# A change to a kernel

A Trainium2 kernel in Tile. Each change is traced through the code before it is run; then its result is given, and at the end why.

## The inputs

From the reference program:

~~~python
D_MODEL = 2048
BATCH = 1
SEQ = 256
DEPTH = 1
D_MIX = D_MODEL
MLSTM_WIDTH = D_MIX // 2
MLSTM_HEADS = 4
MLSTM_HEAD_DIM = MLSTM_WIDTH // MLSTM_HEADS
MLSTM_CHUNK = 128
CONV_WIDTH = 4
S5_WIDTH = D_MIX - MLSTM_WIDTH
S5_GROUP = 16
S5_GROUPS = S5_WIDTH // S5_GROUP
S5_STATE = 64
S5_DT_MIN = 1e-3
S5_DT_MAX = 1e-1
PEER_HEADS = 8
PEER_NKEYS = 128
PEER_EXPERTS = PEER_NKEYS * PEER_NKEYS
PEER_TOPK = 16
PEER_QDIM = 256
PEER_BLOCK = 128
RMS_EPS = 1e-6
N_IN = 4 * MLSTM_WIDTH + 2 * MLSTM_HEADS + S5_WIDTH
HEAD_DIM = 128
SB_HEADS = 6
SB_BLOCK = 128
DIL_GROUPS = ((128, 1), (512, 4), (2048, 16))
DIL_HEADS_PER_GROUP = 2
DIL_HEADS = DIL_HEADS_PER_GROUP * len(DIL_GROUPS)
GLA_HEADS = 4
GLA_DK = 128
GLA_DV = 256
GLA_GATE_RANK = 16
GLA_GATE_TAU = 16.0
GLA_CHUNK = 64
N_BRANCH = 3
D_FF = -(-8 * D_MODEL // (3 * 256)) * 256
N_MOD = 6
EPS = 1e-6
SB_W = SB_HEADS * HEAD_DIM
DIL_W = DIL_HEADS * HEAD_DIM
DIL_OUT_W = DIL_HEADS_PER_GROUP * HEAD_DIM
def setup_inputs(seed=0):
    out = dict(first_inputs(seed))
    for name, value in second_inputs(seed + 1).items():
        if name != "x":
            out[name + "_2"] = value
    return out
def setup_inputs(seed=0):
    import zlib
    import numpy as np
    out = dict(_drawn_inputs(seed))
    spreads = {}
    factors = {'s5_lambda_re': 47.088,
     'norm1_gain_2': 8.0,
     'norm2_gain_2': 8.0,
     'sb_q_gain_2': 34.215,
     'sb_k_gain_2': 30.419,
     'dil_q_gain_2': 8.0,
     'dil_k_gain_2': 8.0,
     'b_gla_a_2': 8.0,
     'gla_out_gain_2': 8.0}
    for name, (base, spread) in spreads.items():
        noise = np.random.default_rng([zlib.crc32(name.encode()), seed]).standard_normal(out[name].shape)
        drawn = base * np.exp(spread * noise) if base else spread * noise
        out[name] = __import__('jax').numpy.asarray(drawn.astype(out[name].dtype))
    for name, factor in factors.items():
        out[name] = (out[name] * factor).astype(out[name].dtype)
    return out
~~~

## The kernel

This version passes the check below. Parts that the changes do not touch are left out, as marked.

~~~python
import math
from contextlib import ExitStack, contextmanager
import numpy as np
import concourse.bass as bass
import concourse.bacc as bacc
import concourse.tile as tile
from concourse import mybir
from concourse.bass_utils import run_bass_kernel_spmd
F32 = mybir.dt.float32
F32R = mybir.dt.float32r
BF16 = mybir.dt.bfloat16
I32 = mybir.dt.int32
# ... lines 13 to 15 left out
OP = mybir.AluOpType
# ... lines 17 to 19 left out
D = 2048
T = 256
KD = D // 128
EPS = 1e-6
NEG = -1e30
RC = 1024
# ... lines 26 to 97 left out
class Kern:
# ... lines 99 to 107 left out
    def add_side(self, gen, q=0):
        self.side[q].append(gen)
# ... lines 110 to 121 left out
    def setup(self):
# ... lines 123 to 125 left out
        self.psG = self.pool("psg", 4, PSUM)
# ... lines 127 to 129 left out
        nc.gpsimd.iota(jp, pattern=[[1, 128]], base=0, channel_multiplier=-1)
        self.ident = c.tile([128, 128], F32, name="ident")
        nc.vector.tensor_scalar(self.ident, jp, 0.0, None, op0=OP.is_equal)
# ... lines 133 to 139 left out
        self.iota = c.tile([128, 128], F32, name="iota")
        nc.gpsimd.iota(self.iota, pattern=[[1, 128]], base=0, channel_multiplier=0,
# ... lines 142 to 145 left out
    def bank(self):
        return self.psS.tile([128, 512], F32, name="b")
# ... lines 148 to 158 left out
    def split(self, r, n):
# ... lines 160 to 163 left out
        nc.scalar.activation(h[:, :n], r, AF.Copy)
        nc.vector.tensor_tensor(l[:, :n], r, h[:, :n].bitcast(F32), op=OP.subtract)
        return h, l
    def gemm(self, wname, widths, KT, xh, xl, cb, steps=1, base=0):
# ... lines 168 to 170 left out
        for i, wn in enumerate(widths):
            P = [self.psG.tile([128, 512], F32, name="g") for _ in range(2)]
            per = RC // wn
            sub = max(1, sc // wn)
            for k0 in range(0, KT, per):
# ... lines 176 to 178 left out
                for j0 in range(0, kn, sub):
                    jn = min(sub, kn - j0)
                    h, l = self.split(r[:, j0 * wn:(j0 + jn) * wn], jn * wn)
                    for j in range(jn):
                        k = k0 + j0 + j
                        hs, ls = h[:, j * wn:(j + 1) * wn], l[:, j * wn:(j + 1) * wn]
                        for tb in range(2):
                            t = slice(tb * 128, tb * 128 + 128)
                            o = P[tb][:, :wn]
                            nc.tensor.matmul(o, xl[:, k, t], hs, start=k == 0, stop=False)
                            nc.tensor.matmul(o, xh[:, k, t], hs, start=False, stop=False)
                            nc.tensor.matmul(o, xh[:, k, t], ls, start=False, stop=k == KT - 1)
# ... lines 191 to 195 left out
        V = self.nc.vector
# ... lines 197 to 203 left out
        V.tensor_tensor(t, r, r, op=OP.mult)
        V.tensor_tensor(t, t, v, op=OP.mult)
        V.tensor_scalar(t, t, -0.5, 1.5, op0=OP.mult, op1=OP.add)
        V.tensor_tensor(r, r, t, op=OP.mult)
        return r
    def transpose4(self, src_aps):
        p = self.bank()
        for i, s in enumerate(src_aps):
            self.nc.tensor.transpose(p[:, i * 128:(i + 1) * 128], s, self.ident)
        return p
    def norm_T(self, X, xh, xl, work, gain, shift=None):
        nc = self.nc
        for tb in range(2):
            sq = work.tile([128, D], F32, name="nsq", bufs=1)
            ss = work.tile([128, 1], F32, name="nss", bufs=2)
            nc.scalar.activation(sq, X[tb], AF.Square, accum_out=ss)
            r = self.rstd(work, ss, D)
            nc.vector.tensor_scalar(sq, X[tb], r, None, op0=OP.mult)
            t = slice(tb * 128, tb * 128 + 128)
            for q in range(4):
                p = self.transpose4([sq[:, (4 * q + i) * 128:(4 * q + i + 1) * 128] for i in range(4)])
                for i in range(4):
# ... lines 226 to 228 left out
                    if shift is None:
                        nc.scalar.activation(xh[:, k, t], pi, AF.Copy, scale=g)
                        nc.vector.scalar_tensor_tensor(xl[:, k, t], pi, g, xh[:, k, t].bitcast(F32),
                                                       op0=OP.mult, op1=OP.subtract)
                    else:
# ... lines 234 to 236 left out
                        nc.scalar.activation(xh[:, k, t], v, AF.Copy)
                        nc.vector.tensor_tensor(xl[:, k, t], v, xh[:, k, t].bitcast(F32), op=OP.subtract)
# ... lines 239 to 248 left out
        V = nc.vector
        dt, mag, th = sm(), sm(), sm()
        nc.scalar.activation(dt, ldt, AF.Exp)
        V.tensor_tensor(mag, lre, dt, op=OP.mult)
        V.tensor_tensor(th, lim, dt, op=OP.mult)
# ... lines 254 to 257 left out
        V.tensor_scalar(k, k, MAGIC, None, op0=OP.subtract)
# ... lines 259 to 261 left out
        for cc in (c1, c2, c3):
# ... lines 263 to 274 left out
        V.tensor_tensor(ar, mag, cs, op=OP.mult)
        V.tensor_tensor(ai, mag, sn, op=OP.mult)
        den, t1, t2, fr, fi, am = sm(), sm(), sm(), sm(), sm(), sm()
        V.tensor_tensor(den, lre, lre, op=OP.mult)
        V.tensor_tensor(t1, lim, lim, op=OP.mult)
        V.tensor_tensor(den, den, t1, op=OP.add)
        V.reciprocal(den, den)
        V.tensor_scalar(am, ar, 1.0, None, op0=OP.subtract)
        yield
        V.tensor_tensor(t1, am, lre, op=OP.mult)
        V.tensor_tensor(t2, ai, lim, op=OP.mult)
        V.tensor_tensor(t1, t1, t2, op=OP.add)
        V.tensor_tensor(fr, t1, den, op=OP.mult)
        V.tensor_tensor(t1, ai, lre, op=OP.mult)
        V.tensor_tensor(t2, am, lim, op=OP.mult)
        V.tensor_tensor(t1, t1, t2, op=OP.subtract)
        V.tensor_tensor(fi, t1, den, op=OP.mult)
# ... lines 292 to 320 left out
    def s5_half(self, p, s, uT=None):
        nc, V, q5 = self.nc, self.nc.vector, self.s5
        pw = q5["pw"]
        ms = slice(16 * s, 16 * s + 16)
# ... lines 325 to 327 left out
        def cmul(dst_r, dst_i, xr, xi, yr, yi):
            bc = lambda z: z[:, :, None].to_broadcast([128, 16, 16])
            V.tensor_tensor(tA, bc(xr), yr, op=OP.mult)
            V.tensor_tensor(tB, bc(xi), yi, op=OP.mult)
            V.tensor_tensor(dst_r, tA, tB, op=OP.subtract)
            yield
            V.tensor_tensor(tA, bc(xr), yi, op=OP.mult)
            V.tensor_tensor(tB, bc(xi), yr, op=OP.mult)
# ... lines 336 to 342 left out
        if s == 0:
            self.dm = p.tile([128, 16], F32, name="s5dm")
            V.tensor_scalar(self.dm, self.jp[:, :16], -112.0, None, op0=OP.is_equal)
        for hf in range(2):
            pr = slice(hf * 64, hf * 64 + 64)
            b = self.bank()
            for n4 in range(4):
                for gr in range(4):
                    m = (4 * s + n4) * 4 + gr
                    o = b[gr * 32:gr * 32 + 32, n4 * 128:(n4 + 1) * 128]
                    for r in range(2):
                        nc.tensor.matmul(o, cpad[pr, r, m, :], GB[pr, r, m - 16 * s].rearrange("p j h -> p (j h)"),
                                         start=r == 0, stop=r == 1, skip_group_check=True,
                                         tile_position=(hf * 64, gr * 32))
            KS = p.tile([128, 4, 128], F32, name="s5ks", bufs=1)
            nc.scalar.activation(KS.rearrange("p a b -> p (a b)"), b, AF.Copy)
# ... lines 359 to 364 left out
            V.tensor_tensor(dr, dr, self.dm[:, None, :].to_broadcast([128, 16, 16]), op=OP.mult)
# ... lines 366 to 380 left out
        for q in (2 * s, 2 * s + 1):
            b = self.bank()
            bv = b.rearrange("p (mq r hf x) -> p mq r hf x", mq=2, r=2, hf=2)
            for mq2 in range(2):
                mq = 2 * q + mq2
                gt = p.tile([128, 4, 2, 128], F32, name="s5g1", bufs=1)
                for r in range(2):
                    pt = self.transpose4([GB[:, r, mq * 4 + gr - 16 * s].rearrange("p j h -> p (j h)")
                                          for gr in range(4)])
                    nc.scalar.activation(gt[:, :, r], pt.rearrange("p (a b) -> p a b", a=4), AF.Copy)
                yield
                for hf in range(2):
                    for gr in range(4):
                        g = hf * 32 + mq * 4 + gr
                        nc.tensor.matmul(bv[gr * 32:gr * 32 + 32, mq2, :, hf, :], U[:, g, :],
                                         gt[:, gr, :, hf * 64:hf * 64 + 64], start=True, stop=True,
                                         skip_group_check=True, tile_position=(0, gr * 32))
                yield
            VS = p.tile([128, 2, 2, 2, 64], F32, name="s5vs", bufs=1)
            nc.scalar.activation(VS.rearrange("p a r h x -> p (a r h x)"), b, AF.Copy)
            b = self.transpose4([VS[:, a, r].rearrange("p h x -> p (h x)") for a in range(2) for r in range(2)])
            bv = b.rearrange("p (a r g c) -> p a r g c", a=2, r=2, g=4)
            for a in range(2):
                mq = 2 * q + a
                for r in range(2):
                    V.tensor_copy(Vt[:, :, r, mq * 4:mq * 4 + 4].rearrange("p c g -> p g c"), bv[:, a, r])
            yield
    def s5_main(self, p, ys):
        nc, V = self.nc, self.nc.vector
        U, Vt = self.U, self.Vt
        pw, cr, ci = self.s5["pw"], self.s5["cr"], self.s5["ci"]
        E = nc.gpsimd
        G2s = {}
        def make_g2(s):
            ms = slice(16 * s, 16 * s + 16)
# ... lines 416 to 418 left out
            bc = lambda z: z[:, ms, None].to_broadcast([128, 16, 16])
            for i in range(8):
                xr, xi = pw[:, i, 0], pw[:, i, 1]
                E.tensor_tensor(tA, bc(xr), cr[:, ms], op=OP.mult)
                E.tensor_tensor(tB, bc(xi), ci[:, ms], op=OP.mult)
                E.tensor_tensor(G2[:, 0, :, i, :], tA, tB, op=OP.subtract)
                E.tensor_tensor(tA, bc(xr), ci[:, ms], op=OP.mult)
                E.tensor_tensor(tB, bc(xi), cr[:, ms], op=OP.mult)
                E.tensor_tensor(tA, tA, tB, op=OP.add)
                E.tensor_scalar(G2[:, 1, :, i, :], tA, -1.0, 0.0, op0=OP.mult, op1=OP.add)
# ... lines 429 to 441 left out
        for s in range(2):
# ... lines 443 to 445 left out
            for hf in range(2):
                q = hf * 2 + s
                b = self.bank()
                t0 = p.tile([128, 8, 16, 16], F32, name="s5t0", bufs=1)
                for j in range(8):
                    nc.gpsimd.dma_start(t0[j * 16:(j + 1) * 16], self.Kd[:, 7 - j:15 - j, q * 256:(q + 1) * 256]
                                        .rearrange("h s (g o) -> h s g o", o=16))
                yield
                for n4 in range(4):
                    mq = s * 4 + n4
                    for gr in range(4):
                        g = hf * 32 + mq * 4 + gr
                        o = b[gr * 32:gr * 32 + 32, n4 * 128:(n4 + 1) * 128]
                        nc.tensor.matmul(o, U[:, g, :], t0[:, :, n4 * 4 + gr, :], start=n4 == 0, stop=False,
                                         skip_group_check=True, tile_position=(0, gr * 32))
                pr = slice(hf * 64, hf * 64 + 64)
                for n4 in range(4):
                    for gr in range(4):
                        m = (s * 4 + n4) * 4 + gr
                        o = b[gr * 32:gr * 32 + 32, n4 * 128:(n4 + 1) * 128]
                        for r in range(2):
                            nc.tensor.matmul(o, S[pr, :, r, m], G2[pr, r, m - 16 * s].rearrange("p i o -> p (i o)"),
                                             start=False, stop=r == 1, skip_group_check=True,
                                             tile_position=(hf * 64, gr * 32))
                h4 = hf * 8 + s * 4
                nc.scalar.activation(YS[:, h4:h4 + 4].rearrange("p a b -> p (a b)"), b, AF.Copy)
                yield
        yg = p.tile([128, 64, 32], F32, name="s5a")
        for q in range(4):
            b = self.transpose4([YS[:, q * 4 + i] for i in range(4)])
            nc.scalar.activation(yg[:, q * 16:(q + 1) * 16, :].rearrange("p g c -> p (g c)"), b, AF.Gelu)
# ... lines 477 to 486 left out
        for gt in range(8):
            b = self.bank()
            for s in range(2):
                nc.tensor.matmul(b[:, s * 256:(s + 1) * 256], glu[:, gt, s, :], yT[:, gt].rearrange("p i c -> p (i c)"),
                                 start=s == 0, stop=s == 1, skip_group_check=True)
# ... lines 492 to 496 left out
    def mlstm_gates(self, p, gt):
        nc, V = self.nc, self.nc.vector
# ... lines 499 to 504 left out
        V.tensor_scalar(lf, x, 0.0, None, op0=OP.min)
        V.tensor_tensor(lf, lf, e, op=OP.subtract)
        b = self.bank()
        lff = lf.rearrange("p a b -> p (a b)")
        nc.tensor.matmul(b[:, 0:8], self.tri, lff, start=True, stop=False, skip_group_check=True)
        nc.tensor.matmul(b[:, 8:16], self.ones, lff, start=False, stop=True, skip_group_check=True)
# ... lines 511 to 516 left out
        for c in range(2):
            pt = self.transpose4([r[:, c, h:h + 1].to_broadcast([128, 128]) for h in range(4)])
            rr = p.tile([128, 512], F32, name=f"mg_row{c}")
            nc.scalar.activation(rr, pt, AF.Copy)
# ... lines 521 to 524 left out
        V.tensor_scalar(mu, mu, 0.0, None, op0=OP.max)
# ... lines 526 to 532 left out
        V.tensor_scalar(cm, self.jp, 0.0, NEG, op0=OP.is_gt, op1=OP.mult)
        self.cm = cm
        yield
    def mlstm_head(self, p, h, qT, kT, V1, hm):
        nc, V = self.nc, self.nc.vector
# ... lines 538 to 544 left out
        for i in range(2):
            b = self.bank()
            nc.tensor.matmul(b[:, :257], kw[:, i * 128:(i + 1) * 128], V1[:, 0, hh], start=True, stop=True)
            nc.scalar.activation(C0[:, i], b[:, :257], AF.Copy)
        yield
        for c in range(2):
            t = slice(c * 128, c * 128 + 128)
# ... lines 552 to 568 left out
            b = self.bank()
# ... lines 570 to 575 left out
            nc.scalar.activation(wt, pt[:, :128], AF.Copy)
            b = self.bank()
            nc.tensor.matmul(b[:, :257], wt, V1[:, c, hh], start=True, stop=True)
            num = p.tile([128, 257], F32, name="ml_num", bufs=2)
            if c:
                b2 = self.bank()
                for i in range(2):
                    nc.tensor.matmul(b2[:, :257], qh[i][:, t], C0[:, i], start=i == 0, stop=i == 1)
                nc.scalar.activation(num, b2[:, :257], AF.Copy, scale=si)
                V.tensor_tensor(num, num, b[:, :257], op=OP.add)
            else:
                nc.scalar.activation(num, b[:, :257], AF.Copy)
# ... lines 588 to 593 left out
            nc.scalar.activation(sq, num[:, :256], AF.Square, accum_out=ss)
# ... lines 595 to 597 left out
    def phase_a(self):
        nc, V, A = self.nc, self.nc.vector, self.A
        with ExitStack() as ex:
            xh = self.act.tile([128, KD, T], F32R, name="xh")
            xl = self.act.tile([128, KD, T], F32R, name="xl")
            with self.tc.tile_pool(name="pa0", bufs=1) as p0:
# ... lines 604 to 608 left out
                self.norm_T(X, xh, xl, p0, self.vecs[:, 0:16])
# ... lines 610 to 616 left out
            self.add_side(self.s5_params(s5))
            def cb_u(i, P):
                ntr = 4 if i == 0 else 2
                g0 = (0, 4, 6)[i]
                for tb in range(2):
                    s = mp.tile([128, 512], F32, name="ev", bufs=2)
                    nc.scalar.activation(s[:, :ntr * 128], P[tb][:, :ntr * 128], AF.Copy)
# ... lines 624 to 628 left out
            off = self.gemm("w_in", W_IN_TILES[:3], KD, xh, xl, cb_u, steps=1)
            self.dump("d_uT", uT.rearrange("p g j c -> p (g j c)"))
            self.add_side(self.s5_half(s5, 0, uT))
            self.add_side(self.s5_half(s5, 1))
            self.add_side(self.s5_main(s5, ys))
            self.add_side(self.mlstm_gates(mp, gt), 1)
# ... lines 635 to 638 left out
            def cb(i, P):
                half, kind = divmod(i, 4)
                if kind == 3:
# ... lines 642 to 644 left out
                    return self.add_side(fin(half, og), 1)
                if kind == 2:
                    V1 = mp.tile([128, 2, 2, 257], F32, name="V1")
                    nc.gpsimd.memset(V1[:, :, :, 256:257], 1.0)
                    for tb in range(2):
                        nc.scalar.activation(V1[:, tb, :, 0:256], P[tb].rearrange("p (h e) -> p h e", h=2), AF.Copy)
                    for h in range(2):
                        self.add_side(self.mlstm_head(mp, half * 2 + h, cur[0], cur[1], V1, hm), 1)
                    return
                y4 = cur[kind] = mp.tile([128, 4, T], F32, name=("qT", "kT")[kind])
                for tb in range(2):
                    s = mp.tile([128, 512], F32, name="ev", bufs=2)
                    nc.scalar.activation(s, P[tb], AF.Copy)
# ... lines 658 to 673 left out
            self.gemm("w_in", W_IN_TILES[3:], KD, xh, xl, cb, steps=2, base=off)
# ... lines 675 to 677 left out
            mix_h = self.act.tile([128, KD, T], F32R, name="xh")
            mix_l = self.act.tile([128, KD, T], F32R, name="xl")
            nc.scalar.activation(mix_h[:, 8:16], ys, AF.Copy)
            V.tensor_tensor(mix_l[:, 8:16], ys, mix_h[:, 8:16].bitcast(F32), op=OP.subtract)
            for q in range(2):
                for tb in range(2):
                    z = hm[tb][:, q * 512:(q + 1) * 512]
                    b = self.transpose4([z[:, n * 128:(n + 1) * 128] for n in range(4)])
                    t = slice(tb * 128, tb * 128 + 128)
                    for n in range(4):
# ... lines 688 to 690 left out
                        nc.scalar.activation(mix_h[:, k, t], bn, AF.Copy, scale=g)
# ... lines 692 to 695 left out
        nc, V, A = self.nc, self.nc.vector, self.A
        for tb in range(2):
# ... lines 698 to 705 left out
    def ada(self, z, j0, j1):
        nc = self.nc
        cr, jk = z[:, 0], z[:, 1, 0:RC]
# ... lines 709 to 711 left out
        for j in range(j0, j1):
            nb, hf = divmod(j, 2)
            r = self.raw(w[nb * 128:(nb + 1) * 128, hf * RC:(hf + 1) * RC], RC)
            nc.vector.scalar_tensor_tensor(jk, r, 1.0, cr[:, hf * RC:(hf + 1) * RC], op0=OP.mult, op1=OP.mult,
                                           accum_out=self.macc[:, j:j + 1])
            yield
    def peer_scores(self, p, xh, xl):
        nc, V, A = self.nc, self.nc.vector, self.A
        sk = p.tile([128, 2, 128], F32, name="sk")
        nc.sync.dma_start(sk.rearrange("p a b -> p (a b)"), A["subk"])
        v16, i16 = self.v16, self.i16
        def topk(sc, tb, hp):
            v, ix = v16[:, tb, hp], i16[:, tb, hp]
# ... lines 725 to 734 left out
        def cb(i, P):
            for tb in range(2):
                s = p.tile([128, 512], F32, name="pev", bufs=2)
                nc.scalar.activation(s, P[tb], AF.Copy)
                b = self.transpose4([s[:, n * 128:(n + 1) * 128] for n in range(4)])
                qt = p.tile([128, 512], F32, name="pqt", bufs=2)
                nc.scalar.activation(qt, b, AF.Copy)
                b = self.bank()
                for n in range(4):
                    nc.tensor.matmul(b[:, n * 128:(n + 1) * 128], qt[:, n * 128:(n + 1) * 128], sk[:, n % 2],
                                     start=n == 0, stop=n == 3, skip_group_check=True)
                sc = p.tile([128, 512], F32, name="psc", bufs=3)
                nc.scalar.activation(sc, b, AF.Copy)
                self.add_side(tops(i, tb, sc))
        self.gemm("wq", [512] * 4, KD, xh, xl, cb)
    def peer_choose(self, ws):
        nc, V = self.nc, self.nc.vector
        i1T, i2T, wT = self.i1T, self.i2T, self.wT
# ... lines 753 to 762 left out
        for tb in range(2):
            vv = self.v16[:, tb].rearrange("p (h s) k -> p s h k", s=2)
            fi = w(2, 8, 16)
            for s in range(2):
                V.tensor_copy(fi[:, s], self.i16[:, tb].rearrange("p (h s) k -> p s h k", s=2)[:, s])
# ... lines 768 to 770 left out
            for i0, ni, nj in self.CAND:
                for dst, src in ((cs, vv), (ce, fi)):
                    V.tensor_tensor(dst[:, :, o:o + ni * nj].rearrange("p h (i j) -> p h i j", i=ni),
                                    src[:, 0, :, i0:i0 + ni, None].to_broadcast([128, 8, ni, nj]),
                                    src[:, 1, :, None, 0:nj].to_broadcast([128, 8, ni, nj]), op=OP.add)
# ... lines 776 to 790 left out
            for h in range(8):
                oh = w(16, 50)
                V.tensor_tensor(oh, self.iota[:, None, 0:50].to_broadcast([128, 16, 50]),
                                pf[:, h, :, None].to_broadcast([128, 16, 50]), op=OP.is_equal)
                V.tensor_tensor(oh, oh, ce[:, h, None, :].to_broadcast([128, 16, 50]), op=OP.mult)
                V.tensor_reduce(te[:, h], oh, axis=AX.X, op=OP.add)
                if h % 2:
                    off[0] -= 1600
                yield
            ei = w(2, 128).bitcast(I32)
            V.tensor_copy(ei[:, 0], te.rearrange("p h k -> p (h k)"))
            V.tensor_scalar(ei[:, 1], ei[:, 0], 127, None, op0=OP.bitwise_and)
            V.tensor_scalar(ei[:, 0], ei[:, 0], 7, None, op0=OP.logical_shift_right)
            ef = w(2, 128)
            V.tensor_copy(ef, ei)
            mx = w(8)
            V.tensor_copy(mx, tv[:, :, 0])
            V.tensor_tensor(tv, tv, mx[:, :, None].to_broadcast([128, 8, 16]), op=OP.subtract)
            nc.scalar.activation(tv, tv, AF.Exp)
            V.tensor_reduce(mx, tv, axis=AX.X, op=OP.add)
            V.reciprocal(mx, mx)
            V.tensor_tensor(tv, tv, mx[:, :, None].to_broadcast([128, 8, 16]), op=OP.mult)
            yield
            b = self.transpose4([ef[:, 0], ef[:, 1], tv.rearrange("p h k -> p (h k)")])
            t = slice(tb * 128, tb * 128 + 128)
            for n, d in enumerate((i1T, i2T, wT)):
                nc.scalar.activation(d[:, t], b[:, n * 128:(n + 1) * 128], AF.Copy)
            yield
# ... lines 819 to 883 stand in the diff
             for tb in range(2)]
        v = self.A["peer_v"]
        sc = self.stp[1]
        for i2 in range(128):
            w = p.tile([128, 2, T], F32R, name="uev", bufs=2)
            src = AT[:, i2 // 64, :, i2 % 64]
            nc.scalar.activation(w[:, 0], src, AF.Copy)
            V.tensor_tensor(w[:, 1], src, w[:, 0].bitcast(F32), op=OP.subtract)
            for hf in range(D // RC):
                r = self.raw(bass.AP(tensor=v.tensor, offset=v.offset + i2 * D + hf * RC,
                                     ap=[[128 * D, 128], [1, RC]]), RC)
                for s0 in range(0, RC, sc):
                    h, l = self.split(r[:, s0:s0 + sc], sc)
                    for n2 in range(sc // 512):
                        hs, ls = h[:, n2 * 512:(n2 + 1) * 512], l[:, n2 * 512:(n2 + 1) * 512]
                        n = (hf * RC + s0) // 512 + n2
                        for tb in range(2):
                            o = P[tb][n]
                            t = slice(tb * 128, tb * 128 + 128)
                            nc.tensor.matmul(o, w[:, 1, t], hs, start=i2 == 0, stop=False)
                            nc.tensor.matmul(o, w[:, 0, t], hs, start=False, stop=False)
                            nc.tensor.matmul(o, w[:, 0, t], ls, start=False, stop=i2 == 127)
                self.step(steps)
        self.drain()
        return P
    def phase_b(self, pa_out):
        nc, V, A = self.nc, self.nc.vector, self.A
        tp = self.tc.tile_pool
        with tp(name="pb", bufs=1) as p:
            self.i1T, self.i2T, self.wT = (p.tile([128, T], F32, name=f"p{n}T") for n in range(3))
            self.v16 = p.tile([128, 2, 16, 16], F32, name="v16")
            self.i16 = p.tile([128, 2, 16, 16], U32, name="i16")
            with tp(name="px", bufs=1) as px, self.stream(4, 1024, 2):
                X = [px.tile([128, D], F32, name=f"X{tb}") for tb in range(2)]
                if pa_out is not None:
                    self.add_side(self.ada(px.tile([128, 2, D], F32, name="adaw"), 0, 60), 1)
                    self.mixer_out(X, *pa_out)
                else:
                    for tb in range(2):
                        nc.sync.dma_start(X[tb], A["h1"][tb * 128:(tb + 1) * 128])
                        nc.gpsimd.dma_start(self.h1d[tb * 128:(tb + 1) * 128], X[tb])
                    self.add_side(self.ada(px.tile([128, 2, D], F32, name="adaw"), 0, 60), 1)
                xh = self.act.tile([128, KD, T], F32R, name="xh")
                xl = self.act.tile([128, KD, T], F32R, name="xl")
                self.norm_T(X, xh, xl, px, self.vecs[:, 16:32])
                self.peer_scores(px, xh, xl)
                self.drain()
# ... lines 931 to 941 stand in the diff
                for tb in range(2):
                    nc.gpsimd.dma_start(h1[:, tb], self.h1d[tb * 128:(tb + 1) * 128])
                for tb in range(2):
                    for n in range(4):
                        z = h1[:, tb, n * 512:(n + 1) * 512]
                        V.tensor_tensor(z, z, P[tb][n], op=OP.add)
        def final_norm(p):
            X = []
            fg = self.act.tile([128, 2, D], F32, name="xl")
            nc.gpsimd.dma_start(fg[:, 0], A["fg_row"])
            for tb in range(2):
                x = p.tile([128, D], F32, name=f"X{tb}")
                ss = p.tile([128, 1], F32, name="fss", bufs=2)
                nc.scalar.activation(fg[:, 1], h1[:, tb], AF.Square, accum_out=ss)
                r = self.rstd(p, ss, D, "frs")
                V.scalar_tensor_tensor(x, h1[:, tb], r, fg[:, 0], op0=OP.mult, op1=OP.mult)
                X.append(x)
            return X
        return final_norm
    def modulation(self):
        nc, V = self.nc, self.nc.vector
        p = self.xp
        v2 = self.v2 = p.tile([128, 32 + 96 + 6], F32, name="vecs2")
        nc.gpsimd.dma_start(v2, self.A["vecs2"])
# ... lines 966 to 976 left out
    def gate_row(self, p, i):
        g = p.tile([128, D], F32, name="grow")
        for q in range(4):
            b = self.transpose4([self.mod[3 * i + 2][:, 4 * q + n:4 * q + n + 1].to_broadcast([128, 128])
                                 for n in range(4)])
            self.nc.scalar.activation(g[:, q * 512:(q + 1) * 512], b, AF.Copy)
        return g
    def masks(self, p):
        nc, V = self.nc, self.nc.vector
# ... lines 986 to 991 left out
        V.tensor_scalar(self.tris, jp, 0.0, None, op0=OP.is_lt)
# ... lines 993 to 1022 left out
        nc.gpsimd.iota(ii, pattern=[[1, 128]], base=0, channel_multiplier=0)
        jj = p.tile([128, 128], I32, name="w1", bufs=2)
        nc.gpsimd.iota(jj, pattern=[[0, 128]], base=0, channel_multiplier=1)
        V.tensor_tensor(ii, ii, jj, op=OP.bitwise_xor)
# ... lines 1027 to 1029 left out
        V.tensor_scalar(m2, jp, 0.0, 1000.0, op0=OP.is_lt, op1=OP.mult)
        V.tensor_tensor(xf, xf, m2, op=OP.add)
# ... lines 1032 to 1040 left out
    def headnorm(self, p, s, n):
        nc, V = self.nc, self.nc.vector
# ... lines 1043 to 1048 left out
        V.tensor_tensor(sv, sv, r[:, :, None].to_broadcast([128, n, 128]), op=OP.mult)
    def sb_head(self, p, h):
        nc, V = self.nc, self.nc.vector
        q, k = self.sbqk[:, h], self.sbqk[:, 6 + h]
        b = self.bank()
        nc.tensor.matmul(b[:, 0:256], k[:, 0:128], q, start=True, stop=False, skip_group_check=True)
        nc.tensor.matmul(b[:, 256:384], k[:, 128:256], q[:, 128:256], start=False, stop=True, skip_group_check=True)
# ... lines 1056 to 1058 left out
        nc.scalar.activation(z, b[:, :384], AF.Copy, scale=128.0 ** -0.5)
# ... lines 1060 to 1063 left out
        V.scalar_tensor_tensor(lb, z, 0.0, e, op0=OP.min, op1=OP.subtract)
        V.tensor_tensor(z, lb, z, op=OP.subtract)
        V.tensor_tensor(z, z, self.sbm, op=OP.mult)
        b = self.bank()
        nc.tensor.matmul(b[:, 0:256], self.tris, z[:, 0:256], start=True, stop=False, skip_group_check=True)
        nc.tensor.matmul(b[:, 128:256], self.ones, z[:, 256:384], start=False, stop=False, skip_group_check=True)
        nc.tensor.matmul(b[:, 256:384], self.tris, z[:, 256:384], start=False, stop=True, skip_group_check=True)
# ... lines 1071 to 1073 left out
        V.tensor_tensor(lb, lb, self.sbm, op=OP.mult)
        v = self.vsb
        b = self.bank()
        vs = lambda tb: v[:, tb, h * 128:(h + 1) * 128]
        nc.tensor.matmul(b[:, 0:256], vs(0), lb[:, 0:256], start=True, stop=False, skip_group_check=True)
        nc.tensor.matmul(b[:, 128:256], vs(1), lb[:, 256:384], start=False, stop=True, skip_group_check=True)
        self.put_ob(h, slice(0, 256), b[:, 0:256])
        yield
    def put_ob(self, k, t, src, scale=None):
        nc, V = self.nc, self.nc.vector
        h, l = self.obh[:, k, t], self.obl[:, k, t]
        if scale is None:
            nc.scalar.activation(h, src, AF.Copy)
            V.tensor_tensor(l, src, h.bitcast(F32), op=OP.subtract)
        else:
            nc.scalar.activation(h, src, AF.Copy, scale=scale)
            V.scalar_tensor_tensor(l, src, scale, h.bitcast(F32), op0=OP.mult, op1=OP.subtract)
    def dil_pair(self, p, hh):
        nc, V = self.nc, self.nc.vector
        E, sm = [], p.tile([128, 3, 2], F32, name="dsm")
        e3 = [p.tile([128, 2, 384], F32, name=f"w{i}", bufs=2) for i in range(3)]
        lse = p.tile([128, 3, 2], F32, name="dlse")
        for g in range(3):
            hd = 2 * g + hh
            q, k = self.dqk[:, hd], self.dqk[:, 6 + hd]
            b = self.bank()
            nc.tensor.matmul(b[:, 0:128], q[:, 0:128], k[:, 0:128], start=True, stop=False, skip_group_check=True)
            nc.tensor.matmul(b[:, 128:384], q[:, 128:256], k, start=False, stop=True, skip_group_check=True)
# ... lines 1102 to 1104 left out
            for tb, s in enumerate((slice(0, 128), slice(128, 384))):
# ... lines 1106 to 1108 left out
            for tb, s in enumerate((slice(0, 128), slice(128, 384))):
                nc.scalar.activation(e[:, s], e[:, s], AF.Exp, bias=nm[:, tb:tb + 1], accum_out=sm[:, g, tb:tb + 1])
            nc.scalar.activation(lse[:, g], sm[:, g], AF.Ln)
            V.tensor_tensor(lse[:, g], lse[:, g], m, op=OP.add)
            E.append(e)
# ... lines 1114 to 1117 left out
        V.tensor_tensor(lse, lse, m[:, None, :].to_broadcast([128, 3, 2]), op=OP.subtract)
# ... lines 1119 to 1121 left out
        V.tensor_tensor(sm, sm, m[:, None, :].to_broadcast([128, 3, 2]), op=OP.mult)
        V.reciprocal(sm, sm)
        V.tensor_tensor(sm, sm, lse, op=OP.mult)
        yield
        pts = []
        for g in range(3):
            e = E[g]
            for tb, s in enumerate((slice(0, 128), slice(128, 384))):
# ... lines 1130 to 1132 left out
            nc.scalar.activation(pt, b[:, :384], AF.Copy)
            pts.append(pt)
            yield
        o = self.bank()
        for g in range(3):
            vs = lambda tb: self.vdil[:, tb, (2 * g + hh) * 128:(2 * g + hh + 1) * 128]
            nc.tensor.matmul(o[:, 0:256], vs(0), pts[g][:, 0:256], start=g == 0, stop=False, skip_group_check=True)
            nc.tensor.matmul(o[:, 128:256], vs(1), pts[g][:, 256:384], start=False, stop=g == 2, skip_group_check=True)
        self.put_ob(6 + hh, slice(0, 256), o[:, 0:256])
        yield
    def gla(self, p, aT):
        nc, V, E = self.nc, self.nc.vector, self.nc.gpsimd
        wa = p.tile([16, 512], F32, name="T5")
        nc.gpsimd.dma_start(wa, self.A["w_gla_a"])
# ... lines 1147 to 1149 left out
        for tb in range(2):
            b = self.bank()
            nc.tensor.matmul(b, aT[:, tb * 128:(tb + 1) * 128], wa, start=True, stop=True)
# ... lines 1153 to 1161 left out
            b = self.bank()
            for h in range(4):
                nc.tensor.matmul(b[:, h * 128:(h + 1) * 128], x[:, h * 128:(h + 1) * 128], self.tri64,
                                 start=h == 0, stop=h == 3, skip_group_check=True)
            nc.scalar.activation(C[:, :, tb * 128:(tb + 1) * 128], b.rearrange("p (h t) -> p h t", h=4), AF.Copy)
# ... lines 1167 to 1169 left out
        caus = self.tri[:, None, :].to_broadcast([128, 4, 128])
        def pairs(blocks, qe, ke, mask):
            for bi, (jb, ib) in blocks:
                b = self.bank()
                for h in range(4):
                    nc.tensor.matmul(b[:, h * 128:(h + 1) * 128], ke[:, h, jb * 128:(jb + 1) * 128],
                                     qe[:, h, ib * 128:(ib + 1) * 128], start=h == 0, stop=h == 3,
                                     skip_group_check=True)
                bv = b.rearrange("p (h i) -> p h i", h=4)
                if mask is None:
                    nc.scalar.activation(SC[:, bi], bv, AF.Copy)
                elif mask is caus:
                    V.tensor_tensor(SC[:, bi], bv, caus, op=OP.mult)
                else:
                    V.copy_predicated(SC[:, bi], mask[:, None, :].to_broadcast([128, 4, 128]), bv)
        diag = ((0, (0, 0)), (1, (1, 1)))
        C4 = C.rearrange("p h (n c) -> p h n c", c=64)
        for lv in (7, 6, 5, 4, 3, 2, 1, 0):
# ... lines 1188 to 1190 left out
            if lv < 6:
                hb = 2 ** lv
                for h in range(4):
                    cv = C[:, h].rearrange("p (n c) -> p n c", c=2 * hb)
                    V.tensor_tensor(Dt[:, h].rearrange("p (n c) -> p n c", c=2 * hb), cv,
                                    cv[:, :, hb - 1:hb].to_broadcast([128, T // (2 * hb), 2 * hb]), op=OP.subtract)
                V.scalar_tensor_tensor(Dt, Dt, -1.0, Dt, op0=OP.mult, op1=OP.min)
            else:
                D4 = Dt.rearrange("p h (n c) -> p h n c", c=64)
                last = lambda n: C4[:, :, n, 63:64].to_broadcast([128, 4, 64])
# ... lines 1201 to 1213 left out
            E.tensor_tensor(ke, k, Dt, op=OP.mult)
# ... lines 1215 to 1223 left out
        for h in range(4):
            for ib in range(2):
                b = self.bank()
# ... lines 1227 to 1233 left out
                nc.scalar.activation(sq, b[:, :256], AF.Square, accum_out=ss)
# ... lines 1235 to 1237 left out
    def gla_out(self, half, rg):
        nc, V = self.nc, self.nc.vector
        for tb in range(2):
# ... lines 1241 to 1243 left out
            for n in range(4):
                self.put_ob(8 + half * 4 + n, slice(tb * 128, tb * 128 + 128), b[:, n * 128:(n + 1) * 128],
                            self.v2[:, 132 + n % 2:133 + n % 2])
            yield
    def phase_c(self, get_x):
        nc, V, A = self.nc, self.nc.vector, self.A
# ... lines 1250 to 1253 left out
        with self.stream(4, 1024, 2), ExitStack() as ex2:
            with tp(name="pn", bufs=1) as pn:
# ... lines 1256 to 1258 left out
                xh = self.act.tile([128, KD, T], F32R, name="xh")
                xl = self.act.tile([128, KD, T], F32R, name="xl")
                self.norm_T(X, xh, xl, pn, self.gain[0], self.mod[0])
            with ExitStack() as ex:
# ... lines 1263 to 1271 left out
                def heads(P, n, dst, h0, gains):
                    for tb in range(2):
                        s = w.tile([128, 512], F32, name="pev", bufs=2)
                        nc.scalar.activation(s[:, :n * 128], P[tb][:, :n * 128], AF.Copy)
                        self.headnorm(w, s[:, :n * 128], n)
                        b = self.transpose4([s[:, i * 128:(i + 1) * 128] for i in range(n)])
                        for i in range(n):
                            nc.scalar.activation(dst[:, h0 + i, tb * 128:(tb + 1) * 128], b[:, i * 128:(i + 1) * 128],
                                                 AF.Copy, scale=gains(h0 + i))
                sbg = lambda h: self.v2[:, 128 + h // 6:129 + h // 6]
                dlg = lambda h: self.v2[:, 130 + h // 6:131 + h // 6]
                def qk_cols(P, c0, n, h0, scale):
                    for tb in range(2):
                        s = w.tile([128, 512], F32, name="pev", bufs=2)
                        nc.scalar.activation(s[:, :n * 128], P[tb][:, c0:c0 + n * 128], AF.Copy, scale=scale)
# ... lines 1287 to 1289 left out
                def cb(i, P):
                    if i == 0:
                        for tb in range(2):
                            s = w.tile([128, 16], F32, name="pga", bufs=2)
                            V.tensor_copy(s, P[tb][:, 0:16])
                            b = self.bank()
# ... lines 1296 to 1302 left out
                    elif i < 5:
                        for tb in range(2):
                            nc.scalar.activation(self.vgla[:, tb, (i - 3) * 512:(i - 2) * 512], P[tb], AF.Copy)
                        if i == 4:
                            self.add_side(self.gla(w, aT))
# ... lines 1308 to 1312 left out
                    elif i < 10:
                        wd = 512 if i == 8 else 256
                        for tb in range(2):
                            nc.scalar.activation(self.vsb[:, tb, (i - 8) * 512:(i - 8) * 512 + wd], P[tb][:, :wd], AF.Copy)
                        for h in (range(4), range(4, 6))[i - 8]:
                            self.add_side(self.sb_head(w, h))
# ... lines 1319 to 1323 left out
                    elif i < 15:
                        wd = 512 if i == 13 else 256
                        for tb in range(2):
                            nc.scalar.activation(self.vdil[:, tb, (i - 13) * 512:(i - 13) * 512 + wd], P[tb][:, :wd],
                                                 AF.Copy)
                        if i == 14:
                            for hh in range(2):
                                self.add_side(self.dil_pair(w, hh))
                    else:
# ... lines 1333 to 1337 left out
                        self.add_side(self.gla_out(i - 15, rg))
                self.gemm("w_in_2", W2_TILES, KD, xh, xl, cb)
# ... lines 1340 to 1342 left out
                for n in range(4):
# ... lines 1344 to 1347 left out
                    self.gemm("w_gates", [512] * 3, KD, xh, xl, cb_g, base=n * 3 * D * 512)
# ... lines 1349 to 1364 left out
                yh = self.act.tile([128, KD, T], F32R, name="xh")
                yl = self.act.tile([128, KD, T], F32R, name="xl")
                for n in range(4):
                    for tb in range(2):
                        t = slice(tb * 128, tb * 128 + 128)
                        b = self.transpose4([yb[n // 2][:, n % 2 * 2 + tb, i * 128:(i + 1) * 128] for i in range(4)])
                        bv = b.rearrange("p (k t) -> p k t", k=4)
                        nc.scalar.activation(yh[:, 4 * n:4 * n + 4, t], bv, AF.Copy)
                        V.tensor_tensor(yl[:, 4 * n:4 * n + 4, t], bv, yh[:, 4 * n:4 * n + 4, t].bitcast(F32),
# ... lines 1374 to 1378 left out
            with tp(name="po", bufs=1) as p:
                gr = self.gate_row(p, 0)
                def cb_o(i, P):
                    for tb in range(2):
                        s = slice(i * 512, (i + 1) * 512)
# ... lines 1384 to 1387 left out
                xh = self.act.tile([128, KD, T], F32R, name="xh")
                xl = self.act.tile([128, KD, T], F32R, name="xl")
                self.norm_T(X, xh, xl, p, self.gain[1], self.mod[3])
                for tb in range(2):
                    self.dump(f"d_x{tb}", X[tb])
            with tp(name="pf", bufs=1) as p:
                fh = p.tile([128, FT, T], F32R, name="fh")
                fl = p.tile([128, FT, T], F32R, name="fl")
                def cb_f(i, P):
                    for tb in range(2):
                        t = slice(tb * 128, tb * 128 + 128)
# ... lines 1399 to 1402 left out
                        bv = b[:, :256].rearrange("p (k t) -> p k t", k=2)
                        h = fh[:, 2 * i:2 * i + 2, t]
                        nc.scalar.activation(h, bv, AF.Copy)
                        V.tensor_tensor(fl[:, 2 * i:2 * i + 2, t], bv, h.bitcast(F32), op=OP.subtract)
                self.gemm("w_ffn_in", [512] * 22, KD, xh, xl, cb_f)
                gr = self.gate_row(p, 1)
                def cb_z(i, P):
                    for tb in range(2):
                        s = slice(i * 512, (i + 1) * 512)
# ... lines 1412 to 1416 left out
def build(tc, A, phases="abc"):
    with ExitStack() as ctx:
# ... lines 1419 to 1426 left out
        if phases == "a":
            with tc.tile_pool(name="px", bufs=1) as px, k.stream(4, 1024, 2):
# ... lines 1429 to 1432 left out
        else:
            with k.stream(4, 1024, 2):
                for _ in k.ada(k.act.tile([128, 2, D], F32, name="xl"), 0, 192):
# ... lines 1436 to 1459 left out
~~~

## The check

Each version is built for the chip and then run in the instruction-level simulator with its race detector on. The run must end, and the outputs must be finite and agree with the reference within bounds. A version can fail by a data race, a semaphore race, a deadlock, NaN or inf, wrong values, a read of memory that it has not written, or a refusal by the build. The simulator fills memory that was never written with NaN and refuses most reads of bytes that still belong to an earlier tile. Tile gives a tile its slot at its first write; tiles of one tag take their slots in the order in which the code first writes them, while other ready work may be reordered; a deadlock over slots is found when the kernel is built.

## Change 1, to the kernel above

~~~diff
--- before.py
+++ after.py
@@ -819,65 +819,53 @@
         assert off[0] <= 16384
     def peer_u(self, p, AT, xh, xl):
         nc, V = self.nc, self.nc.vector
+        self.udone = self.gdone = 0
         def cb(i, P):
             for tb in range(2):
                 s = p.tile([128, 512], F32, name="uev", bufs=2)
-                nc.scalar.activation(s, P[tb], AF.Copy)
+                nc.scalar.activation(s, P[tb], AF.Gelu)
                 b = self.transpose4([s[:, n * 128:(n + 1) * 128] for n in range(4)])
                 q, i4 = divmod(i, 16)
-                V.tensor_copy(AT[:, q, tb * 128:(tb + 1) * 128, 4 * i4:4 * i4 + 4].rearrange("p t i -> p i t"),
-                              b.rearrange("p (i t) -> p i t", i=4))
+                bv = b.rearrange("p (i t) -> p i t", i=4)
+                z = AT[:, q, tb * 128:(tb + 1) * 128, 4 * i4:4 * i4 + 4].rearrange("p t i -> p i t")
+                g = min(max(self.gdone - tb * 128, 0), 128)
+                if g:
+                    V.tensor_tensor(z[:, :, :g], z[:, :, :g], bv[:, :, :g], op=OP.mult)
+                if g < 128:
+                    V.tensor_copy(z[:, :, g:], bv[:, :, g:])
+            self.udone = i + 1
         self.gemm("peer_u", [512] * 32, KD, xh, xl, cb)
         self.drain()
-    def peer_weights(self, AT):
-        nc, V = self.nc, self.nc.vector
-        NB = 16
-        wa = self.act.tile([128, 32, 128], F32, name="xh")
-        wb = self.act.tile([128, 32, 128], F32, name="xl")
-        act = wb[:, 24:26].rearrange("p a b -> p (a b)")
-        jk = wb[:, 26:28]
-        n1, n2, n3 = [0], [0], [0]
-        o1s = {}
-        def select(b0):
-            for t0 in range(b0, b0 + NB, 4):
-                o1 = wa[:, n1[0] * 4:n1[0] * 4 + 4]
-                n1[0] = (n1[0] + 1) % 8
-                o1s[t0] = o1
-                for t in range(4):
-                    V.tensor_scalar(o1[:, t], self.iota, self.i1T[:, t0 + t:t0 + t + 1], None, op0=OP.is_equal)
-                b = self.transpose4([o1[:, t] for t in range(4)])
-                ot = wb[:, n2[0] * 4:n2[0] * 4 + 4]
-                n2[0] = (n2[0] + 1) % 3
-                nc.scalar.activation(ot.rearrange("p a b -> p (a b)"), b, AF.Copy)
-                b = self.psG.tile([128, 512], F32, name="g")
-                for t in range(4):
-                    nc.tensor.matmul(b[:, t * 128:(t + 1) * 128].rearrange("p (q i) -> p q i", q=2),
-                                     ot[:, t], AT[:, :, t0 + t, :], start=t == 0, stop=t == 3, skip_group_check=True)
-                for t in range(4):
-                    V.scalar_tensor_tensor(jk[:, t % 2], self.iota, self.i2T[:, t0 + t:t0 + t + 1],
-                                           b[:, t * 128:(t + 1) * 128],
-                                           op0=OP.is_equal, op1=OP.mult, accum_out=act[:, t0 + t:t0 + t + 1])
-            a = act[:, b0:b0 + NB]
-            nc.scalar.activation(a, a, AF.Gelu)
-            V.tensor_tensor(a, a, self.wT[:, b0:b0 + NB], op=OP.mult)
-        def put(b0):
-            for t0 in range(b0, b0 + NB, 4):
-                o1 = o1s.pop(t0)
-                b = self.psG.tile([128, 512], F32, name="g")
-                for t in range(4):
-                    o2 = wb[:, 12 + n3[0]]
-                    n3[0] = (n3[0] + 1) % 12
-                    V.tensor_scalar(o2, self.iota, self.i2T[:, t0 + t:t0 + t + 1], act[:, t0 + t:t0 + t + 1],
-                                    op0=OP.is_equal, op1=OP.mult)
-                    nc.tensor.matmul(b[:, t * 128:(t + 1) * 128], o1[:, t], o2,
-                                     start=t == 0, stop=t == 3, skip_group_check=True)
-                nc.scalar.activation(AT[:, :, t0:t0 + 4].rearrange("p q t i -> p t q i"),
-                                     b.rearrange("p (t q i) -> p t q i", t=4, q=2), AF.Copy)
-        for b0 in range(0, T, NB):
-            select(b0)
-            if b0:
-                put(b0 - NB)
-        put(T - NB)
+    def peer_gates(self, AT):
+        nc, V, E = self.nc, self.nc.vector, self.nc.gpsimd
+        O1 = self.v16.rearrange("p a b c -> p (a b c)").rearrange("p (n t i) -> p n t i", n=2, t=2)
+        O2 = self.i16.rearrange("p a b c -> p (a b c)").bitcast(F32).rearrange("p (n t i) -> p n t i", n=2, t=2)
+        io = self.iota[:, None, :].to_broadcast([128, 2, 128])
+        for t0 in range(0, T, 4):
+            b = self.bank()
+            for n in range(2):
+                t = slice(t0 + 2 * n, t0 + 2 * n + 2)
+                bc = lambda z: z[:, t, None].to_broadcast([128, 2, 128])
+                E.tensor_tensor(O1[:, n], io, bc(self.i1T), op=OP.is_equal)
+                E.tensor_tensor(O2[:, n], io, bc(self.i2T), op=OP.is_equal)
+                E.tensor_tensor(O2[:, n], O2[:, n], bc(self.wT), op=OP.mult)
+            yield
+            for n in range(2):
+                for m in range(2):
+                    o = 2 * n + m
+                    nc.tensor.matmul(b[:, o * 128:(o + 1) * 128], O1[:, n, m], O2[:, n, m],
+                                     start=o == 0, stop=o == 3, skip_group_check=True)
+            bv = b.rearrange("p (t q i) -> p q t i", t=4, q=2)
+            yield
+            for q in range(2):
+                c = min(max(4 * self.udone - 64 * q, 0), 64)
+                z = AT[:, q, t0:t0 + 4, :]
+                if c:
+                    V.tensor_tensor(z[:, :, :c], z[:, :, :c], bv[:, q, :, :c], op=OP.mult)
+                if c < 64:
+                    nc.scalar.activation(z[:, :, c:], bv[:, q, :, c:], AF.Copy)
+            self.gdone = t0 + 4
+            yield
     def peer_v(self, p, AT, steps=1):
         nc, V = self.nc, self.nc.vector
         P = [[(self.psG if n < 2 else self.psS).tile([128, 512], F32, name="g" if n < 2 else "b") for n in range(4)]
@@ -931,11 +919,11 @@
             with tp(name="pu", bufs=1) as pu, self.stream(4, 512, 3):
                 AT = pu.tile([128, 2, T, 64], F32, name="AT")
                 self.add_side(self.peer_choose(AT[:, 1].rearrange("p a b -> p (a b)")))
+                self.add_side(self.peer_gates(AT))
                 self.peer_u(pu, AT, xh, xl)
                 for n, z in enumerate((self.i1T, self.i2T, self.wT)):
                     self.dump(f"d_p{n}", z)
                 self.dump("d_AT", AT.rearrange("p a b c -> p (a b c)"))
-                self.peer_weights(AT)
                 self.add_side(self.ada(self.act.tile([128, 2, D], F32, name="xl"), 60, 192), 1)
                 P = self.peer_v(pu, AT, steps=1)
                 h1 = self.act.tile([128, 2, D], F32, name="xh")
~~~

### Trace

1. The diff, in order.
 - `peer_u`: adds the Python counters `self.udone` and `self.gdone`. The copy out of `P[tb]` becomes Gelu. The write into `AT` splits at column `g` into a multiply and a copy.
 - `peer_weights` is removed, with its `act` tiles "xh" and "xl", its psG tiles "g" and its scratch views.
 - `peer_gates` is a new generator. O1 lies over `v16`, O2 over `i16`, it takes one psS bank per four tokens, runs Pool operations, four matmuls and two evacuations into `AT`.
 - `phase_b`: `add_side(self.peer_gates(AT))` follows the side of `peer_choose`, and the call of `peer_weights` is gone.

2. Algebra. Let token t have 128 picks, each with (i1, i2, w). The old code selected u[i1, i2], took Gelu, multiplied by w and scattered with `o1`, `o2`. The result is the sum over picks of w·gelu(u) at (i1, i2). The new result is gelu(u)[i1, i2] times the sum of w over picks at that cell. Two heads that pick one expert give the same sum either way. Cells with no pick get zero times a finite Gelu. The two forms are equal apart from rounding.

3. Layout. The old select contracted `ot` (i1 on partitions) with `AT[:, :, t, :]`, so the partition of `AT` is i1 and (q, i) is i2. The new matmul has lhsT `O1[:, n, m]` = [pick, i1] and rhs `O2[:, n, m]` = [pick, i2], so its output is [i1, i2]. Column block o = 2n+m holds token t0+o. `"p (t q i) -> p q t i"` with t=4, q=2 gives i=64, and 4·2·64 = 512. `bv[:, q, :, :c]` is [128, 4, c], like `z[:, :, :c]`.

4. Do the views fit? `v16` is [128,2,16,16] F32, 512 elements, and n·t·i = 2·2·128 = 512. `i16` has 512 U32 words, and the bitcast keeps 4 bytes. `z[:, t, None]` is [128,2,1] and broadcasts to [128,2,128]; the iota view does the same. `bc` is called in the same trip that binds `t`, so no late closure value is read.

5. Are the operands legal? Pool reads `iota`, `i1T`, `i2T`, `wT`, O2 and writes O1, O2, all SBUF. The Trainium skill's PSUM page bars GpSimd only from PSUM. Both VectorE multiplies take one PSUM input (`bv`) and one SBUF input, within the limit of one that the same page states. The outputs are F32 in SBUF. Whether the builder accepts `is_equal` in a Pool `tensor_tensor` is not shown by any printed line; the passing code shows mult, subtract and add there. This stays as a small residue. O2 is written by one Pool instruction and read by the next on the same partitions, so each Q7 core sees its own writes, and Tile adds its waits too.

6. Who still needs `v16` and `i16`? `peer_scores` fills them, and `self.drain()` ends that. `peer_choose` reads both for tb=0 and tb=1. The gates start after it if side queue 0 runs its generators one after another. The body of the stepping code is left out; `s5_params`, `s5_half`, `s5_main` are put on one queue and each needs the former's results, so the passing kernel rests on that order. After `peer_choose` no printed line reads either tile. The write-after-read against its last copy is within Tile's tracking, because the tile is the same.

7. The scratch of `peer_choose` is `AT[:, 1]`. Could a new write hit it early? Gates write it only after `peer_choose` has ended. `cb` writes q=1 from i=16. Each i has KT/per = 16/2 = 8 k-trips, so if a step goes with each trip, at least 128 steps come before then. `peer_choose` has at least 10 printed yields per tb plus some unseen ones, likely far below 128. That margin is unchanged by the diff.

8. Split bookkeeping, first trips. Suppose `peer_choose` ends when `udone`=4. Gates at t0=0: q=0 has c=16, so columns 0..15 are multiplied and 16..63 copied; q=1 has c=0, all copied. `gdone`=4. No yield lies between reading `udone`, the writes and `gdone`. Then `cb(4)`: q=0, i4=4, columns 16..19. tb=0 has g=4: tokens 0..3 hold gates and are multiplied, 4..127 are copied. tb=1 has g=max(4-128,0)=0, all copied. `udone`=5.

9. Middle trip. With `gdone`=132 and i=20: q=1, i4=4, columns 16..19. tb=0 has g=128, so the branch `if g < 128` is skipped. tb=1 has g=4: multiply tokens 128..131, copy the rest. The gates for t0=132 with `udone`=21: q=0 has c=64 and no copy; q=1 has c=84-64=20, so 0..19 are multiplied. Columns 16..19 of token 132 were copied by `cb(20)`, because 132 ≥ its `gdone`. Each cell gets one copy and then one multiply.

10. Last trip. After i=31, `udone`=32 gives c=64 for both q. `self.drain()` runs whatever is then left of the gates, up to t0=252, `gdone`=256. Every cell is written before `peer_v` reads `AT`. If the gates end early, `cb` has g=128 for both tb, which also holds. Both counters are set at the head of `peer_u`, before the gemm can step the generator.

11. PSUM. Does the bank `b` taken before two yields block others? Its slot comes at its first write, the matmul o=0 after the first yield. It is held over the second yield while `cb` may use psS banks one at a time. `peer_v` takes four tiles "b" from psS at once, so at least four slots exist. Each transpose in `cb` is evacuated before the next is written, so two banks at most are pending. No cycle arises. `peer_v` first writes its tiles after the drain.

12. Accumulation flags in `b`: start at o=0 clears the bits of the whole bank, and o=1..3 then overwrite disjoint columns with the bits clear. All four come from one uninterrupted stretch of trace. Could o=2 run before o=0? Its Pool inputs are made later than those of o=0, and Tile tracks the bank. Evacuations by ScalarE (`z[:, :, c:]`) and VectorE (`z[:, :, :c]`) read one bank; the Trainium skill's PSUM page names that a collision if simultaneous, and Tile's bank tracking serializes two engines on one tensor's bank.

13. Reuse of O1[:, n] at the next t0: Pool must wait for the matmuls of the previous t0, a plain write-after-read on one tile. `cb` writes to `AT` and gates writes to `AT` overlap by access and are ordered in trace order.

14. Removed scratch: the `act` tiles "xh" and "xl" of `peer_weights` vanish. The next "xl" is the ada tile and the next "xh" is `h1`, whose first writes wait on the last gemm reads of the old ones. No remaining line reads `wa`, `wb` or `act`. SBUF use does not grow.

15. Values: Gelu reads all of `P[tb]` after its stop, for a full 512 columns, and is finite there. Products stay in F32 with fp32 matmuls, as the old scatter did.

16. Weighing. No fault followed from a step. The riskiest new access is the multiply of `z[:, :, :g]` in `cb`, which must find gates there; `self.gdone = t0 + 4`, set right after the evacuations without a yield, closes it. The residue is Pool `is_equal` and the unseen stepping code. The forecast is that the version will pass.

Verdict before the run: it passes the check (chance of passing: 84 in 100).

### Result

The version was refused by the build.

~~~text
AssertionError: tensor_tensor on nc.gpsimd: is_equal with in0 dt.float32, in1 dt.float32 and out dt.float32 has no Pool-engine datapath: with a floating-point out the Pool engine runs only pow, or add, subtract and mult on floating-point inputs (neuron-cc: NCC_IBIR766 "the Pool engine only supports pow/add/subtract/mult for float TensorTensor", or NCC_IXCG966 / NCC_IXCG083 when in0 is a 32- or 64-bit integer); use nc.vector.tensor_tensor
  line 837, in peer_u: self.gemm("peer_u", [512] * 32, KD, xh, xl, cb)
  line 191, in gemm: self.step(steps)
  line 115, in step: next(q[0])
  line 849, in peer_gates: E.tensor_tensor(O1[:, n], io, bc(self.i1T), op=OP.is_equal)
~~~

## Trying a fix

Step 5 left this open as a residue without deciding it. The message says that `is_equal` with F32 inputs and an F32 output has no datapath on the Pool engine, which for a floating-point output runs only pow, or add, subtract and mult. `peer_gates` binds `E` to `nc.gpsimd`, so the first generator step that reaches it from `peer_u`'s `self.gemm` stops at the `O1` comparison with `i1T`. The next line, the `O2` comparison with `i2T`, has the same slip and would be refused next. Both lines came with the change. The third Pool line is a `mult` of F32 operands and is allowed, as are the printed `E` lines in `make_g2` and `gla`. A repair can put both comparisons on an engine that has them; the kernel's own `V.tensor_tensor(oh, ...)` in `peer_choose` already runs `is_equal` on broadcast F32 operands.

~~~diff
--- before.py
+++ after.py
@@ -847,6 +847,6 @@
                 t = slice(t0 + 2 * n, t0 + 2 * n + 2)
                 bc = lambda z: z[:, t, None].to_broadcast([128, 2, 128])
-                E.tensor_tensor(O1[:, n], io, bc(self.i1T), op=OP.is_equal)
-                E.tensor_tensor(O2[:, n], io, bc(self.i2T), op=OP.is_equal)
+                V.tensor_tensor(O1[:, n], io, bc(self.i1T), op=OP.is_equal)
+                V.tensor_tensor(O2[:, n], io, bc(self.i2T), op=OP.is_equal)
                 E.tensor_tensor(O2[:, n], O2[:, n], bc(self.wT), op=OP.mult)
             yield
~~~

VectorE accepts this comparison with the same broadcast shapes in `peer_choose`, so the refusal should go. The new edge is `O2[:, n]`, written by VectorE and then multiplied in place by Pool; Tile orders both accesses on one tile. Tile counts, slots and space stay as they were. The remaining risk is a second fault that the early stop hid, in the `i16` bitcast view, the split writes into `AT` or the bank held over a yield; the printed lines show none. Chance of passing: 85 in 100.

The patched version passed the check.

The run confirms that both comparisons build on VectorE and that the rest of `peer_gates` builds, runs and agrees with the reference; the patched version was not run on a chip. The comparison in `peer_choose` has the same pattern of broadcasts but not the same shapes: it covers [128, 16, 50], not [128, 2, 128], and the line that makes its operand `pf` is left out. The edge on `O2[:, n]` is also not the only new one: `O1[:, n]` now passes from VectorE to TensorE, and the next comparisons into both views wait on VectorE for the matmuls that read them. The patch cures the fault and needs no waits except those of the data; the two comparisons now take their place in VectorE's queue. It gives up only the change's placement of the two comparisons on Pool; the multiply by `wT` stays there.

## Why change 1 failed

By the rule in the message, the choice of engine is part of whether an operation is legal. Before the change the selection compared on VectorE, with `V.tensor_scalar` in `select` and `put` and `V.scalar_tensor_tensor` in `select`, so none of its comparisons fell under the rule.

On a chip. The build refuses this version, so no program exists and nothing reaches a chip.

The trace in hindsight. Step 5 met the fault and set it aside. It wrote that whether the builder accepts `is_equal` in a Pool `tensor_tensor` "is not shown by any printed line", called this "a small residue", and went on. Step 16 repeated the residue, and the verdict still gave 84. Step 5 had tested memory access and operand count, but not the operation against engine and dtype.

The printed code held a strong hint. Every Pool `tensor_tensor` shown in the passing kernel, in `make_g2` and in `gla`, uses mult, subtract or add. Every printed comparison there in a `tensor_tensor` or `tensor_scalar` runs on VectorE, those of the removed `select` included, so the change moved the comparison to a new engine.

Step 11 claimed "two banks at most are pending" because each transpose in `cb` is evacuated before the next is written. That holds in the order of the code, but with at least four psS slots nothing shown forces it on the schedule. Step 12 leaned on "Tile tracks the bank" to keep o=0 before o=2; two TensorE instructions on one bank get queue order only.

Step 1 counted "two evacuations" per four tokens. When `c` lies strictly between 0 and 64 for one `q`, that `q` takes both a multiply and a copy, so there are three. Steps 8 to 10, on the counters, agree with the code, and the patched version keeps that logic and passes.

To carry over. When a change moves elementwise work to `nc.gpsimd`, check each operation together with its input and output dtypes: by the message, a Pool `tensor_tensor` with a float output takes only pow, or add, subtract and mult on float inputs, so a comparison is refused.
